# A change to a kernel

A Trainium2 kernel in Tile. Each change is traced through the code before it is run; then its result is given, and at the end why.

## The inputs

From the reference program:

~~~python
D_MODEL = 1024
BATCH = 1
SEQ = 1024
DEPTH = 1
N_META = 16
HEAD_DIM = 64
MIX_WIDTH = D_MODEL
W_A = MIX_WIDTH // 2
W_B = MIX_WIDTH - W_A
N_HEADS_A = W_A // HEAD_DIM
N_HEADS_B = W_B // HEAD_DIM
CONV_A_WIDTH = 3
CONV_B_WIDTH = 31
IN_PROJ_WIDTH = 3 * W_A + 2 * W_B
D_FF = ((8 * D_MODEL // 3 + 255) // 256) * 256
RMS_EPS = 1e-6
LN_EPS = 1e-5
kernel_name = "hybrid_shortconv_conformer_block"
_drawn_inputs = setup_inputs
def setup_inputs(seed: int = 0) -> dict:
    key = jax.random.key(seed)
    ks = jax.random.split(key, 20)
    f32 = jnp.float32
    def nrm(k, shape, scale):
        return jax.random.normal(k, shape, f32) * scale
    def gain(k, n):
        return jnp.ones((DEPTH, n), f32) + 0.05 * jax.random.normal(k, (DEPTH, n), f32)
    return {
        "x": jax.random.normal(ks[0], (BATCH, SEQ, D_MODEL), f32),
        "meta_tokens": nrm(ks[1], (N_META, D_MODEL), 1.0),
        "pre_mix_norm": gain(ks[2], D_MODEL),
        "w_in": nrm(ks[3], (DEPTH, D_MODEL, IN_PROJ_WIDTH), D_MODEL ** -0.5),
        "conv_a_w": nrm(ks[4], (DEPTH, CONV_A_WIDTH, W_A), CONV_A_WIDTH ** -0.5),
        "conv_b_w": nrm(ks[5], (DEPTH, CONV_B_WIDTH, W_B), CONV_B_WIDTH ** -0.5),
        "conv_b_bias": nrm(ks[6], (DEPTH, W_B), 0.02),
        "ln_b_gain": gain(ks[7], W_B),
        "ln_b_bias": nrm(ks[8], (DEPTH, W_B), 0.02),
        "w_out": nrm(ks[9], (DEPTH, MIX_WIDTH, D_MODEL), MIX_WIDTH ** -0.5),
        "post_mix_norm": gain(ks[10], D_MODEL),
        "pre_ffn_norm": gain(ks[11], D_MODEL),
        "w_gate": nrm(ks[12], (DEPTH, D_MODEL, D_FF), D_MODEL ** -0.5),
        "w_up": nrm(ks[13], (DEPTH, D_MODEL, D_FF), D_MODEL ** -0.5),
        "w_down": nrm(ks[14], (DEPTH, D_FF, D_MODEL), D_FF ** -0.5),
        "post_ffn_norm": gain(ks[15], D_MODEL),
    }
def setup_inputs(seed=0):
    import zlib
    import numpy as np
    out = dict(_drawn_inputs(seed))
    spreads = {}
    factors = {'conv_b_bias': 3.372, 'ln_b_bias': 6.503}
    for name, (base, spread) in spreads.items():
        noise = np.random.default_rng([zlib.crc32(name.encode()), seed]).standard_normal(out[name].shape)
        drawn = base * np.exp(spread * noise) if base else spread * noise
        out[name] = __import__('jax').numpy.asarray(drawn.astype(out[name].dtype))
    for name, factor in factors.items():
        out[name] = (out[name] * factor).astype(out[name].dtype)
    return out
~~~

## The kernel

This version passes the check below. Parts that the changes do not touch are left out, as marked.

~~~python
from contextlib import ExitStack
import concourse.bass as bass
import concourse.tile as tile
from concourse import mybir
from concourse.masks import make_identity
from concourse._compat import with_exitstack
F32 = mybir.dt.float32
F32R = mybir.dt.float32r
AF = mybir.ActivationFunctionType
ALU = mybir.AluOpType
PSUM = bass.MemoryType.PSUM
P = 128
D = 1024
SEQ = 1024
META = 16
PAD = 4
TT = PAD + META + SEQ
T3 = TT // 3
CA = 3
CB = 31
TC = SEQ + CA - 1
C3 = TC // 3
G0 = CB - 1 - META - PAD
DFF = 2816
KD = D // P
NF = DFF // P
NP = NF // 2
HALF = SEQ // 2
RMS_EPS = 1e-6
LN_EPS = 1e-5
RSCALE = -0.5
HEAD = (1, 8, 8, 8)
O_CA = 0
O_CB = O_CA + 4 * CA
O_CBB = O_CB + 4 * CB
O_LG = O_CBB + 4
O_LB = O_LG + 4
NPAR = O_LB + 4
LINE = 16
FILL = 104
NE = CB // 2 + 1
def lines(n):
    return -(-n // LINE) * LINE
@with_exitstack
def hybrid_block(ctx: ExitStack, tc: tile.TileContext, xT, x, w_first, w_in, w_out, w_gate, w_up, w_down, par, g_post, g_ffn, g_out, out):
    nc = tc.nc
    const = ctx.enter_context(tc.tile_pool(name="const", bufs=1))
    dram = ctx.enter_context(tc.tile_pool(name="dram", bufs=1, space=bass.MemoryType.DRAM))
    edge = ctx.enter_context(tc.tile_pool(name="edge", bufs=1, side="right"))
    edge.tile([P, 120], F32, name="edge")
    wp = ctx.enter_context(tc.tile_pool(name="wp", bufs=3))
    sm = ctx.enter_context(tc.tile_pool(name="sm", bufs=2))
    tp = ctx.enter_context(tc.tile_pool(name="tp", bufs=5))
    fill = ctx.enter_context(tc.tile_pool(name="fill", bufs=1))
    fill.tile([P, FILL], F32, name="fill")
    bp = ctx.enter_context(tc.tile_pool(name="bp", bufs=2))
    xs_ = ExitStack()
    xa = xs_.enter_context(tc.tile_pool(name="xa", bufs=8))
    p1 = ExitStack()
    gp = p1.enter_context(tc.tile_pool(name="gp", bufs=4))
    ct = p1.enter_context(tc.tile_pool(name="ct", bufs=2))
    fs = ExitStack()
    fp = fs.enter_context(tc.tile_pool(name="fp", bufs=1, side="right"))
    pa = ExitStack()
    aux = pa.enter_context(tc.tile_pool(name="aux", bufs=2, space=PSUM))
    px = ExitStack()
    ps1 = px.enter_context(tc.tile_pool(name="ps1", bufs=2, space=PSUM))
    order_ = ExitStack()
    order_.enter_context(tc.manual_schedule())
    ident = const.tile([P, P], F32, name="ident")
    ones = const.tile([P, P], F32R, name="ones")
    of = ones.bitcast(F32)
    nc.vector.memset(of, 1.0 / 512.0)
    pw = aux.tile([P, 512], F32, tag="a", name="warm")
    for n in (P,) * 7 + (P // 2,):
        nc.tensor.matmul(pw[:, :n], of, of[:, :n], start=True, stop=True)
    par_ = const.tile([P, lines(NPAR)], F32, name="pr")
    pr = par_[:, :NPAR]
    wsum = const.tile([P, 4, NE], F32, name="wsum")
    def big(name, dt=F32R, pool=None):
        return (pool or xg).tile([P, 4 * HALF], dt, tag="x", name=name)
    def row(pool, tag, name, n, dt=F32, **k):
        return pool.tile([P, n], dt, tag=tag, name=name, **k)
    def blocks(t):
        return t[:, : 4 * HALF].rearrange("p (a b) -> p a b", a=4)
    def mm3(o, lh, ll, rh, rl, start, stop, again=False):
        nc.tensor.matmul(o, lh, rh, start=start, stop=False, skip_group_check=again)
        nc.tensor.matmul(o, lh, rl, start=False, stop=False, skip_group_check=again)
        nc.tensor.matmul(o, ll, rh, start=False, stop=stop, skip_group_check=again)
# ... lines 90 to 92 left out
    def table(f):
        nc.scalar.activation(eps[:, 2:3], eps[:, 0:1], f)
    def rsqrt_n(ss, inv_n, e, n, name):
        v, s, t, r = (sm.tile([P, 16], F32, tag=c, name=f"{c}_{name}")[:, :n] for c in ("v", "s", "tt", "r"))
        at = eps[:, 0:1] if e == RMS_EPS else eps[:, 1:2]
        nc.scalar.activation(s, ss, AF.Abs_reciprocal_sqrt, scale=inv_n, bias=at)
        nc.vector.tensor_scalar(v, ss, inv_n, e, op0=ALU.mult, op1=ALU.add)
        nc.vector.tensor_tensor(t, s, s, op=ALU.mult)
        nc.vector.tensor_tensor(t, t, v, op=ALU.mult)
        nc.vector.scalar_tensor_tensor(r, t, 3.0, s, op0=ALU.subtract, op1=ALU.mult)
        return r
    xhb = [xa.tile([P, 2 * TT], F32R, tag="x", name=f"xh{j}").rearrange("p (a b) -> p a b", a=2) for j in range(4)]
    xlb = [xa.tile([P, 2 * TT], F32R, tag="x", name=f"xl{j}").rearrange("p (a b) -> p a b", a=2) for j in range(4)]
    xh = [xhb[k // 2][:, k % 2, :] for k in range(KD)]
    xl = [xlb[k // 2][:, k % 2, :] for k in range(KD)]
    UNITS = [(c, a) for a in range(1, 4) for c in "gv"] + [(c, a) for a in range(4) for c in "chb"]
    BASE = {"b": 0, "c": 4, "h": 8, "v": 12, "g": 16}
    raw_w, split_w = {}, {}
    def load_unit(u, cuts=(slice(0, D),)):
        ws = raw_w[u] = wp.tile([P, D], F32, tag="ws", name=f"ws_{u[0]}{u[1]}")
        for c in cuts:
            nc.sync.dma_start(ws[:, c], w_in[BASE[u[0]] + u[1]][:, c])
    def split_unit(u, eng=None):
        wh, wl = (wp.tile([P, D], F32R, tag=t, name=f"{t}_{u[0]}{u[1]}") for t in ("wh", "wl"))
        nc.scalar.copy(wh, raw_w[u])
        (eng or nc.gpsimd).tensor_tensor(wl, raw_w[u], wh.bitcast(F32), op=ALU.subtract)
        split_w[u] = [t.rearrange("p (k c) -> p k c", k=KD) for t in (wh, wl)]
    wu = {}
    def load_o(k):
        raw_w["o", k] = wp.tile([P, D], F32, tag="ws", name=f"ws_o{k}")
        nc.sync.dma_start(raw_w["o", k], w_out[k])
    def split_o(k, eng=None):
        if k in (3, 4):
            wu[k] = [held[k - 3][:, q, :] for q in range(2)]
        else:
            wu[k] = [wp.tile([P, D], F32R, tag=t, name=f"{t}_o{k}") for t in ("wh", "wl")]
        nc.scalar.copy(wu[k][0], raw_w["o", k])
        (eng or nc.vector).tensor_tensor(wu[k][1], raw_w["o", k], wu[k][0].bitcast(F32), op=ALU.subtract)
    def third(j):
        return slice(max(j * T3 - PAD, 0), (j + 1) * T3 - PAD)
    def load_x(k, cuts=(slice(None),)):
        t = row(gp, "g", f"xs{k}", G0 + TT)[:, G0 + PAD :] if k in (5, 6) else row(tp, "t", f"xs{k}", TT)[:, PAD:]
        for c in cuts:
            nc.sync.dma_start(t[:, c], xT[k][:, c])
        return t
    sa = [row(gp, "g", f"sa{j}", G0 + TT)[:, G0 + PAD :] for j in range(2)]
    def round_x(k, c=slice(None)):
        nc.scalar.activation(xh[k][:, PAD:][:, c], xs[k][:, c], AF.Copy, scale=mix[:, k : k + 1])
    def rest_x(k, c=slice(None)):
        nc.vector.scalar_tensor_tensor(xl[k][:, PAD:][:, c], xs[k][:, c], mix[:, k : k + 1], xh[k][:, PAD:][:, c].bitcast(F32), op0=ALU.mult, op1=ALU.subtract)
    def square_x(k):
        nc.scalar.activation(sa[k] if k < 2 else xs[k], xs[k], AF.Square)
    def add_x(k):
        nc.vector.tensor_tensor(sa[k % 2], sa[k % 2], xs[k], op=ALU.add)
    xs = {}
    FIRST = [("g", 0), ("v", 0), ("g", 1)]
    NU = len(FIRST) * P
    CUTS = [(0, 1), (1, 2), (2, 3), (3, 5), (5, 8)]
    raw_f = [bp.tile([P, 2 * SEQ], F32, tag="x", name=f"wf{i}") for i in range(2)]
    mix = raw_f[0][:, :KD]
    fh, fl = (fp.tile([P, KD * NU], F32R, tag=t, name=t) for t in ("fh", "fl"))
    for i, u in enumerate(FIRST):
        split_w[u] = [t.rearrange("p (k c) -> p k c", k=KD)[:, :, i * P : (i + 1) * P] for t in (fh, fl)]
    def first_raw(i):
        k0, k1 = CUTS[i]
        o = KD + k0 * NU if k0 < 5 else 0
        return raw_f[k0 // 5][:, o : o + (k1 - k0) * NU]
    def load_first(i, eng=None):
        k0, k1 = CUTS[i]
        if i:
            (eng or nc.sync).dma_start(first_raw(i), w_first[:, KD + k0 * NU : KD + k1 * NU])
        else:
            (eng or nc.sync).dma_start(raw_f[0][:, : KD + NU], w_first[:, : KD + NU])
    def split_first(i, lo=True, hi=True, eng=None):
        c = slice(CUTS[i][0] * NU, CUTS[i][1] * NU)
        if hi:
            (eng or nc.scalar.copy)(fh[:, c], first_raw(i))
        if lo:
            nc.vector.tensor_tensor(fl[:, c], first_raw(i), fh[:, c].bitcast(F32), op=ALU.subtract)
# ... lines 172 to 221 left out
    def mm_k(p, w, k, t0, n, parts):
        for j in range(parts) if isinstance(parts, int) else parts:
            ts_ = slice(t0 + j * n, t0 + (j + 1) * n)
            mm3(p[:, j, :n], w[0][:, k], w[1][:, k], xh[k][:, ts_], xl[k][:, ts_], k == 0, k == KD - 1)
    pu = {(c, 0): ps1.tile([P, 3, 512], F32, tag="p", name=f"p_{c}0") for c in "gv"}
    pg1 = aux.tile([P, 512], F32, tag="a", name="p_g1a")
    def mm_first(u, k, parts=(0, 1, 2)):
        p = pg1.rearrange("p (a b) -> p a b", a=1) if u == FIRST[2] else pu[u]
        mm_k(p, split_w[u], k, 0, T3, (0,) if u == FIRST[2] else parts)
# ... lines 231 to 243 left out
    def three(t):
        return t.rearrange("p (a b) -> p a b", a=3)
# ... lines 246 to 256 left out
    def root_x():
        ss = pu["v", 1] = ps1.tile([P, 3, 512], F32, tag="p", name="p_v1")
# ... lines 259 to 274 left out
    def gate(a):
        sg[a] = row(tp, "t", f"sg{a}", TT)
        if a == 1:
            nc.vector.tensor_tensor(sg[a][:, :T3], pg1[:, :T3], rB[:, :T3], op=ALU.mult)
        j = a == 1
        nc.vector.tensor_tensor(three(sg[a])[:, j:], pu["g", a][:, j:, :T3], rB3[:, j:], op=ALU.mult)
        nc.scalar.activation(sg[a], sg[a], AF.Sigmoid)
        nc.gpsimd.tensor_tensor(sg[a], sg[a], rB, op=ALU.mult)
    def new_g(a):
        eo = row(gp, "g", f"g{a}", G0 + TT).rearrange("p (r n) -> p r n", r=2)
        nc.gpsimd.memset(eo[:, :, : G0 // 2], 0.0)
        gpad[a] = eo[:, 0], eo[:, 1]
        return eo[:, :, G0 // 2 :]
    def value(a):
        o3 = new_g(a)
        n = T3 // 2
        for i in range(3):
            nc.vector.tensor_tensor(o3[:, :, i * n : (i + 1) * n], pu["v", a][:, i, :T3].rearrange("p (n r) -> p r n", r=2), three(sg[a])[:, i].rearrange("p (n r) -> p r n", r=2), op=ALU.mult)
    zt = [bp.tile([P, 2, SEQ], F32, tag="x", name=f"z{a}") for a in range(2)]
# ... lines 294 to 296 left out
    def halves_of(a):
        return z[a][:, :HALF], z[a][:, HALF:]
    def conv_head(a, between=None):
        if HEAD[a] > 1:
            ze, zo = halves_of(a)
            o = gpad[a][1]
            nc.scalar.activation(zo, o[:, :HALF], AF.Identity, scale=wc(a, 0), bias=pr[:, O_CBB + a : O_CBB + a + 1])
            for i in range(1, HEAD[a]):
                t = ct.tile([P, HALF], F32, tag="ct", name=f"ct{a}{i}")
                nc.scalar.activation(t, o[:, i : i + HALF], AF.Copy, scale=wc(a, i))
                nc.gpsimd.tensor_tensor(zo, zo, t, op=ALU.add)
                if between and i == 4:
                    between()
    dd = {}
    def differences(a):
        e, o = gpad[a]
        dd[a] = ct.tile([P, (G0 + TT) // 2], F32, tag="d", name=f"d{a}")
        nc.gpsimd.tensor_tensor(dd[a], e, o, op=ALU.subtract)
        nc.gpsimd.tensor_tensor(e[:, 1:], e[:, 1:], o[:, :-1], op=ALU.subtract)
    def taps(src, w, first, n, init, acc, out):
        for i in range(first, n):
            nc.vector.scalar_tensor_tensor(out if i == n - 1 else acc, src[:, i : i + HALF], w(i), init if i == first else acc, op0=ALU.mult, op1=ALU.add)
            yield
    def by_turns(*gens):
        gens = list(gens)
        while gens:
            for g in gens[:]:
                if next(g, None) is None and g.gi_frame is None:
                    gens.remove(g)
                else:
                    yield
    def conv(a):
        e, o = gpad[a]
        ze, zo = halves_of(a)
        both = aux.tile([P, 512], F32, tag="a", name=f"ac{a}")
        if HEAD[a] > 1:
            nc.scalar.copy(both, zo)
        else:
            nc.scalar.activation(both, o[:, :HALF], AF.Identity, scale=wc(a, 0), bias=pr[:, O_CBB + a : O_CBB + a + 1])
        yield from taps(o, lambda i: wc(a, i), HEAD[a], NE, both, both, both)
        ae = aux.tile([P, 512], F32, tag="a", name=f"ae{a}")
        yield from by_turns(taps(dd[a], lambda i: wb(a, 2 * i), 0, NE, both, ae, ze), taps(e[:, 1:], lambda i: wb(a, 2 * i + 1), 0, NE - 1, both, both, zo))
    def all_taps():
        for a in range(4):
            yield from conv(a)
    conv_taps = all_taps()
    def tap(n):
        for i in range(n):
            next(conv_taps, None)
    yh, yl = [None] * 8, [None] * 8
    T0 = PAD + META
    rC = r2[:, T0 - CA + 1 :]
    rS = rB[:, T0:]
    cs, cv = {}, {}
    wa = lambda a, j: pr[:, O_CA + a * CA + j : O_CA + a * CA + j + 1]
    side_of = lambda a: nc.vector if a == 3 else nc.gpsimd
    def after_c(a):
        cs[a] = row(tp, "t", f"cs{a}", TT)[:, :TC]
        nc.scalar.copy(three(cs[a]), pu["c", a][:, :, :C3])
        side_of(a).tensor_tensor(cs[a], cs[a], rC, op=ALU.mult)
    def after_h(a):
        nc.vector.tensor_tensor(three(cs[a]), pu["h", a][:, :, :C3], three(cs[a]), op=ALU.mult)
        cv[a] = row(tp, "t", f"cv{a}", TT)[:, :SEQ]
        nc.scalar.activation(cv[a], cs[a][:, 0:SEQ], AF.Copy, scale=wa(a, 0))
        for j in range(1, CA):
            u = row(tp, "t", f"u{a}{j}", TT)[:, :SEQ]
            nc.scalar.activation(u, cs[a][:, j : j + SEQ], AF.Copy, scale=wa(a, j))
            side_of(a).tensor_tensor(cv[a], cv[a], u, op=ALU.add)
        side_of(a).tensor_tensor(cv[a], cv[a], rS, op=ALU.mult)
    def after_b(a):
        yh[a], yl[a] = (yap.tile([P, SEQ], F32R, tag="y", name=f"y{c}{a}") for c in "hl")
        for q in range(2):
            s = slice(q * HALF, (q + 1) * HALF)
            nc.vector.tensor_tensor(cv[a][:, s], pu["b", a][:, q, :], cv[a][:, s], op=ALU.mult)
        nc.scalar.copy(yh[a], cv[a])
        if a < 3:
            tap(3)
            rest_y(a)
    def rest_y(a):
        nc.vector.tensor_tensor(yl[a], cv[a], yh[a].bitcast(F32), op=ALU.subtract)
    after = {"g": gate, "v": value, "c": after_c, "h": after_h, "b": after_b}
    GEO = {"g": (0, T3, 3), "v": (0, T3, 3), "c": (T0 - CA + 1, C3, 3), "h": (T0 - CA + 1, C3, 3), "b": (T0, HALF, 2)}
    LN = [(hf, a) for hf in range(2) for a in range(4)]
    hs_ = [slice(hf * HALF, (hf + 1) * HALF) for hf in range(2)]
    ln = {}
    def add_up(srcs, mids, outs):
        for q in range(3):
            for hf in range(2):
                nc.vector.tensor_tensor(outs[hf] if q == 2 else mids[hf], srcs(hf, 0) if q == 0 else mids[hf], srcs(hf, q + 1), op=ALU.add)
    def two_parts(ts, hs, ls):
        for t, h, l in zip(ts, hs, ls):
            nc.scalar.copy(h, t)
            nc.vector.tensor_tensor(l, t, h.bitcast(F32), op=ALU.subtract)
    def mean(ps, hs, ls):
        for p, h, l in zip(ps, hs, ls):
            nc.tensor.matmul(p, ones, h, start=True, stop=False)
            nc.tensor.matmul(p, ones, l, start=False, stop=True)
    def ln_sum():
        ln["zs"] = [ct.tile([P, HALF], F32, tag="ct", name=f"zs{hf}") for hf in range(2)]
        ln["sp"] = [aux.tile([P, 512], F32, tag="a", name=f"zp{hf}") for hf in range(2)]
        add_up(lambda hf, a: z[a][:, hs_[hf]], ln["sp"], ln["zs"])
        ln["zh"] = [ct.tile([P, (G0 + TT) // 2], F32R, tag="d", name=f"zh{hf}")[:, :HALF] for hf in range(2)]
        zl = row(gp, "g", "zl", G0 + TT, F32R)
        ln["zl"] = [zl[:, c] for c in hs_]
        two_parts(ln["zs"], ln["zh"], ln["zl"])
    def ln_mean():
        ln["pm"] = [aux.tile([P, 512], F32, tag="a", name=f"pm{hf}") for hf in range(2)]
# ... lines 404 to 410 left out
        ln["sp"] = [aux.tile([P, 512], F32, tag="a", name=f"qp{hf}") for hf in range(2)]
        ln["sh"], ln["sl"] = [[ct.tile([P, n], F32R, tag=t, name=f"s{c}{hf}")[:, :HALF] for hf in range(2)] for c, t, n in (("h", "d", (G0 + TT) // 2), ("l", "ct", HALF))]
        add_up(lambda hf, a: ln["sq"][hf, a], ln["sp"], [ln["sq"][hf, 0] for hf in range(2)])
        two_parts([ln["sq"][hf, 0] for hf in range(2)], ln["sh"], ln["sl"])
    def ln_var():
        ln["pv"] = [aux.tile([P, 512], F32, tag="a", name=f"pv{hf}") for hf in range(2)]
        mean(ln["pv"], ln["sh"], ln["sl"])
        for hf in range(2):
            s, s2, pv = ln["sq"][hf, 1], ln["sq"][hf, 2], ln["pv"][hf]
            nc.scalar.activation(s, pv, AF.Abs_reciprocal_sqrt, bias=eps[:, 1:2])
            nc.scalar.activation(s2, s, AF.Square)
            nc.vector.scalar_tensor_tensor(s2, pv, LN_EPS, s2, op0=ALU.add, op1=ALU.mult)
            nc.vector.scalar_tensor_tensor(pv, s2, 3.0, s, op0=ALU.subtract, op1=ALU.mult)
        table(AF.Silu)
    def ln_apply():
        for a in range(4):
            for hf in range(2):
                zz = z[a][:, hs_[hf]]
                nc.vector.scalar_tensor_tensor(zz, zz, RSCALE, ln["pv"][hf], op0=ALU.mult, op1=ALU.mult)
            nc.scalar.activation(z[a], z[a], AF.Silu, scale=pr[:, O_LG + a : O_LG + a + 1], bias=pr[:, O_LB + a : O_LB + a + 1])
    gB = {}
    def gains():
        for name, src in (("post", g_post), ("ffn", g_ffn)):
            t = row(tp, "t", f"gB_{name}", TT)[:, :D]
            nc.sync.dma_start(t, src.broadcast_to([P, D]))
            gB[name] = t
    def scale_gains():
        for t in gB.values():
            nc.scalar.mul(t, t, RSCALE)
    def start_g():
        root_x()
        nc.gpsimd.tensor_tensor(r2, rB, rB, op=ALU.mult)
        nc.vector.tensor_tensor(sg[0], sg[0], rB, op=ALU.mult)
        nc.scalar.activation(sg[0], sg[0], AF.Sigmoid)
        nc.vector.tensor_tensor(sg[0], sg[0], rB, op=ALU.mult)
        o3 = new_g(0)
        nc.vector.tensor_tensor(o3, vs.rearrange("p (n r) -> p r n", r=2), sg[0].rearrange("p (n r) -> p r n", r=2), op=ALU.mult)
        differences(0)
    def some(*fs):
        return lambda: [f() for f in fs]
    def begin(a, n, between=None):
        def f():
            differences(a)
            tap(n)
            conv_head(a, between)
        return f
    taps_ = {1: 13, 3: 14, 5: 14, 7: 16, 9: 10, 10: 16, 11: 14}
    LEAD_IN = {i: (lambda n=n: tap(n)) for i, n in taps_.items()}
    LEAD_IN.update({2: begin(1, 14), 4: begin(2, 14, lambda: split_unit(UNITS[6])), 6: some(lambda: conv_head(3), lambda: tap(14)), 8: some(lambda: differences(3), lambda: tap(14))})
    LEAD_IN.update({12: lambda: tap(40), 13: ln_sum, 16: ln_apply, 17: gains})
    AT = {(0, 2): start_g, (14, 1): ln_mean, (15, 3): ln_var}
    for i, u in enumerate(UNITS):
# ... lines 463 to 468 left out
        else:
            split_o(0, nc.gpsimd)
        if i + 2 < len(UNITS):
            load_unit(UNITS[i + 2])
        else:
            load_o(i + 2 - len(UNITS))
        if i:
            after[UNITS[i - 1][0]](UNITS[i - 1][1])
        LEAD_IN.get(i, lambda: None)()
        if u not in pu:
            pu[u] = ps1.tile([P, 3, 512], F32, tag="p", name=f"p_{u[0]}{u[1]}")
        p = pu[u]
        for k in range(KD):
            AT.get((i, k), lambda: None)()
            mm_k(p, split_w[u], k, *(GEO[u[0]] if i else (0, T3, (1, 2))))
        if i == 0:
            fs.close()
            ya = ExitStack()
            yap = ya.enter_context(tc.tile_pool(name="yap", bufs=8, side="right"))
    assert next(conv_taps, 0) == 0
    split_o(1, nc.gpsimd)
    load_o(2)
    after_b(3)
# ... lines 492 to 496 left out
    xg = ctx.enter_context(tc.tile_pool(name="xg", bufs=8, reuse_waits="tile"))
    se = ctx.enter_context(tc.tile_pool(name="se", bufs=2))
    p2 = ExitStack()
    hp = p2.enter_context(tc.tile_pool(name="hp", bufs=3))
    jp = ya.enter_context(tc.tile_pool(name="jp", bufs=2))
    banks = [ctx.enter_context(tc.tile_pool(name=f"b{i}", bufs=1, space=PSUM, reuse_waits="tile")) for i in range(8)]
    def bank(i, name):
        return banks[i].tile([P, 512], F32, tag="p", name=name)
    OUT_BANKS = [(2, 3), (7, 4), (5, 6)]
    held = [xg.tile([P, 2, D], F32R, tag="x", name=f"w_o{k}") for k in (3, 4)]
    for a in range(4):
        if a % 2 == 0:
            yb = [big(f"yb{c}{a}").rearrange("p (a b) -> p a b", a=2) for c in "hl"]
        yh[4 + a], yl[4 + a] = (t[:, a % 2, :] for t in yb)
        oh, ol = (t[4 + a].rearrange("p (n r) -> p r n", r=2) for t in (yh, yl))
        z2 = z[a].rearrange("p (r n) -> p r n", r=2)
        nc.scalar.copy(oh, z2)
# ... lines 514 to 517 left out
    hd = [dram.tile([P, D], F32, tag=f"hd{i}", name=f"hd{i}") for i in range(KD)]
    def leave_psum(i, p, s1, col):
        jk = jp.tile([P, D], F32, tag="jk", name=f"jk{i}", bufs=3)
        for q in range(2):
            d = slice(q * 512, (q + 1) * 512)
            sq = jp.tile([P, 512], F32, tag="sq", name=f"sq{i}{q}")
            nc.scalar.activation(sq, p[q], AF.Square, accum_out=s1[:, 4 * q + col : 4 * q + col + 1])
            nc.vector.tensor_tensor(jk[:, d], p[q], gB["post"][:, d], op=ALU.mult)
        return jk
    raw = {}
    def residual_x(i):
        h = hp.tile([P, D], F32, tag="h", name=f"h{i}")
        nc.sync.dma_start(h, x[i * P : (i + 1) * P, :])
        return h
    def norms(grp, left, s1, hs, between=None, first=None):
        n_ = len(grp)
        v = sm.tile([P, 16], F32, tag="s2", name=f"pm{grp[0]}")
        nc.vector.tensor_tensor(v[:, :n_], s1[:, 0:n_], s1[:, 4 : 4 + n_], op=ALU.add)
        r = rsqrt_n(v[:, :n_], 1.0 / D, RMS_EPS, n_, f"pm{grp[0]}")
        if first:
            first()
        v2 = sm.tile([P, 16], F32, tag="s2", name=f"pf{grp[0]}")
        n = {}
        for q, i in enumerate(grp):
            nc.vector.scalar_tensor_tensor(hs[i], left[i], r[:, q : q + 1], hs[i], op0=ALU.mult, op1=ALU.add)
            n[i] = row(tp, "t", f"hn{i}", TT)[:, :D]
            nc.scalar.activation(n[i], hs[i], AF.Square, accum_out=v2[:, q : q + 1])
            nc.sync.dma_start(hd[i], hs[i])
        if between:
            between()
        r = rsqrt_n(v2[:, :n_], 1.0 / D, RMS_EPS, n_, f"pf{grp[0]}")
        for q, i in enumerate(grp):
            nc.vector.scalar_tensor_tensor(n[i], hs[i], r[:, q : q + 1], gB["ffn"], op0=ALU.mult, op1=ALU.mult)
        return n
    def turn(i, n, at=(0, 1)):
        c = slice((i % 4) * P, (i % 4 + 1) * P)
        for q in range(2):
            pt = bank(at[q], f"pt{i}_{q}")
            for k in range(4):
                nc.tensor.transpose(pt[:, k * P : (k + 1) * P], n[:, (4 * q + k) * P : (4 * q + k + 1) * P], ident)
            p4 = pt.rearrange("p (a b) -> p a b", a=4)
            nc.scalar.copy(raw[q, i // 4][:, :, c], p4)
            if (q, i // 4) == (0, 0):
                nc.scalar.copy(B11[0][:, :, c], p4)
                nc.vector.tensor_tensor(B11[1][:, :, c], p4, B11[0][:, :, c].bitcast(F32), op=ALU.subtract)
    xd = {i: dram.tile([P, D], F32, tag=f"xd{i}", name=f"xd{i}") for i in range(3)}
    def send(i, n, t):
        nc.vector.transpose(t.rearrange("p (j k q) -> p j k q", j=4, k=8), n.rearrange("p (k j q) -> p j k q", k=8, j=4))
        nc.sync.dma_start(xd[i], t)
    def fetch(i, n):
        for j in range(4):
            src = xd[i].rearrange("(i r) (j x) -> j r i x", i=4, j=4)[j]
            nc.sync.dma_start(n[32 * j : 32 * j + 32].rearrange("r (i x) -> r i x", i=4), src)
    def receive(i, n):
        c = slice(i * P, (i + 1) * P)
        split4 = lambda t: t[:, :, c].rearrange("p k (i q) -> p k i q", i=4)
        for q in range(2):
            n4 = n.rearrange("p (i k q) -> p k i q", i=4, k=8)[:, 4 * q : 4 * q + 4]
            if q == 0:
                nc.scalar.copy(split4(B11[0]), n4)
                nc.vector.tensor_tensor(split4(B11[1]), n4, split4(B11[0]).bitcast(F32), op=ALU.subtract)
            nc.scalar.copy(split4(raw[q, 0]), n4)
    st = None
    free = [5, 6, 7, 4, 0, 1, 2, 3]
    def piece(name):
        return st.tile([P, 512], F32, tag="s", name=name)
    def add(o, a, b, eng=None):
        (eng or nc.vector).tensor_tensor(o, a, b, op=ALU.add)
    def sub(o, a, b, eng=None):
        (eng or nc.vector).tensor_tensor(o, a, b, op=ALU.subtract)
    def mul(o, a, b, eng=None):
        (eng or nc.vector).tensor_tensor(o, a, b, op=ALU.mult)
    n_ops = [0]
    def operand_hi(src, name, place=None):
        pool, tag = place or (wp, ("wh", "wl")[n_ops[0] % 2])
        t = pool.tile([P, 2, 512], F32R, tag=tag, name=f"op_{name}", bufs=3)
        if not place:
            n_ops[0] += 1
        nc.scalar.copy(t[:, 0, :], src)
        return t
    def halves(f, o, a, b):
        for h in range(2):
            s = slice(2 * h, 2 * h + 2)
            f(o[:, s, :], a[:, s, :], b[:, s, :])
    names = ("A11", "A12", "A22", "S1", "S2", "S3", "S4")
    gd = {n: [dram.tile([P, 2, 512], F32R, tag=f"gd{n}_{j}", name=f"gd{n}_{j}") for j in range(NP)] for n in names}
    class Pair:
        def __init__(self, j):
            self.j, self.u, self.pb, self.at, self.v = j, {}, {}, {}, {}
            if j > 2:
                for i in range(2):
                    self.load(i)
        def load(self, i, ms=(0, 1)):
            j = self.j
            for m, src in [(m, (w_gate, w_up)[m]) for m in ms]:
                if i == 1 or ((m, j % 2) == (0, 0) if j > 1 else (m, j) == (1, 1)):
                    t = row(tp, "t", f"u{j}{m}{i}", TT)[:, :D]
                else:
                    t = wp.tile([P, D], F32, tag="ws", name=f"u{j}{m}{i}")
                nc.sync.dma_start(t, src[i * NP + j])
                self.u[m, i] = t
        def a_side(self, n, m):
            a11, a12 = self.u[m, 0][:, :512], self.u[m, 0][:, 512:]
            if n not in (1, 2):
                a21, a22 = self.u[m, 1][:, :512], self.u[m, 1][:, 512:]
            if n == 1:
                s = a11
            elif n == 6:
                add(a21, a21, a22)
                sub(a11, a21, a11)
                s = a11
            elif n == 2:
                s = a12
            elif n == 5:
                s = a21
            elif n == 7:
                sub(a21, a22, a11)
                s = a21
            elif n == 3:
                sub(a12, a12, a11)
                s = a12
            else:
                s = a22
            return s
        def product(self, n, ops):
            where = {1: "x1", 2: "x1", 6: "y1", 5: "y2", 7: "x2", 4: "x2", 3: "y3"}[n]
            for m in range(2):
                if n not in (2, 4):
                    self.at[where, m] = free.pop(0)
                    self.pb[where, m] = bank(self.at[where, m], f"{where}{self.j}{m}")
                p = self.pb[where, m]
                ks = [slice(k * P, (k + 1) * P) for k in range(4)]
                if n == 6 and self.j == 0:
                    for q, (l, r) in enumerate(((0, 0), (1, 0), (0, 1))):
                        for k in range(4):
                            nc.tensor.matmul(p, ops[m][:, l, ks[k]], X[n][r][:, k, :], start=q == 0 and k == 0, stop=q == 2 and k == 3)
                    continue
                for k in range(4):
                    mm3(p, ops[m][:, 0, ks[k]], ops[m][:, 1, ks[k]], X[n][0][:, k, :], X[n][1][:, k, :], n not in (2, 4) and k == 0, k == 3, n in (2, 4))
            def left():
                for m in range(2):
                    self.leave(n, m, self.pb[where, m])
                    if n not in (1, 7):
                        free.append(self.at[where, m])
            return left
        def leave(self, n, m, p):
            v, j = self.v, self.j
            if n == 1:
                v["U2", m] = piece(f"U2{j}{m}") if j % 2 else se.tile([P, 512], F32, tag="s", name=f"U2{j}{m}")
# ... lines 667 to 675 left out
            elif n == 5:
                v["U4", m] = piece(f"U4{j}{m}")
                add(v["U4", m], p, v["U2", m])
            elif n == 7:
                v["C22", m] = piece(f"C22{j}{m}")
# ... lines 681 to 685 left out
            else:
                add(v["U2", m], p, v["U2", m])
                self.glu("U2", m)
                if m == 1 and 1 < j < NP - 1:
                    self.sums(nc.gpsimd)
        def glu(self, c, m):
            v = self.v
            if m == 0:
                nc.scalar.activation(v[c, 0], v[c, 0], AF.Silu)
            else:
                mul(v[c, 0], v[c, 0], v[c, 1], None if (self.j, c) == (NP - 1, "U2") else nc.gpsimd)
        def split(self, *names):
            for name in names:
                t, o = self.v.pop(name), gd[name][self.j]
                hi = HI[0][:, n_hi[0] % 4, :]
                n_hi[0] += 1
                nc.scalar.copy(hi, t)
                sub(t.bitcast(F32R), t, hi.bitcast(F32))
                nc.sync.dma_start(o[:, 0, :].bitcast(F32), hi.bitcast(F32))
                nc.sync.dma_start(o[:, 1, :].bitcast(F32), t)
        def sums(self, eng=None):
            v = self.v
            v["A11"], v["A12"], v["S3"], v["A22"] = v["G11"], v["U2", 0], v["U4", 0], v["C22", 0]
            v["S1"] = piece(f"GS1{self.j}")
            add(v["S1"], v["S3"], v["A22"], eng)
            sub(v["S3"], v["A11"], v["S3"], eng)
            v["S2"] = piece(f"GS2{self.j}")
            sub(v["S2"], v["S1"], v["A11"], eng)
            v["S4"] = piece(f"GS4{self.j}")
            sub(v["S4"], v["A12"], v["S2"], eng)
            for k in [k for k in v if k not in names]:
                del v[k]
    def group(grp, ks, at):
        pm = {i: [bank(b, f"po{i}{q}") for q, b in enumerate(OUT_BANKS[j])] for j, i in enumerate(grp)}
        def mm(i, k):
            c = slice(i * P, (i + 1) * P)
            for q in range(2):
                d = slice(q * 512, (q + 1) * 512)
                mm3(pm[i][q], yh[k][:, c], yl[k][:, c], wu[k][0][:, d], wu[k][1][:, d], k == ks[0], k == ks[-1])
        for s, k in enumerate(ks[:-2]):
            at.get(s, lambda: None)()
            for i in grp:
                mm(i, k)
        at.get(6, lambda: None)()
        for i in grp:
            for k in ks[-2:]:
                mm(i, k)
        s1 = sm.tile([P, 16], F32, tag="s1", name=f"s1_{grp[0]}")
        return s1, {i: leave_psum(i, pm[i], s1, q) for q, i in enumerate(grp)}
    def ahead(k=None, n=None):
        def f():
            if k is not None:
                split_o(k)
            if n is not None:
                load_o(n)
        return f
    up, middle = list(range(KD)), [5, 6, 7, 3, 4, 0, 1, 2]
    load_o(4)
    hs = {i: residual_x(i) for i in (0, 1, 2)}
    pairs = {j: Pair(j) for j in range(3)}
    s1, left = group((0, 1, 2), up, {0: ahead(3, 5), 1: ahead(4, 6), 2: lambda: [ahead(5, 7)(), scale_gains(), table(AF.Abs_reciprocal_sqrt)], 3: ahead(6, 0), 4: ahead(7, 1), 6: ahead(None, 2)})
    B11 = [blocks(big(f"B11{j}", pool=bp)) for j in "hl"]
    for q in range(2):
        raw[q, 0] = blocks(big(f"raw{q}0", F32))
    hn = norms((0, 1, 2), left, s1, hs)
    for i in range(3):
        send(i, hn[i], left[i])
    for i in range(3):
        fetch(i, hn[i])
    def turns(*grp, at=(0, 1)):
        return lambda: [turn(i, hn.pop(i), at if q else (0, 1)) for q, i in enumerate(grp)]
    def back(i):
        return lambda: receive(i, hn.pop(i))
    hs = {i: residual_x(i) for i in (3, 4, 5)}
    s1, left = group((3, 4, 5), middle, {1: ahead(0, 5), 2: ahead(1, 6), 3: lambda: [ahead(2, 7)(), back(0)()], 4: back(1), 5: back(2)})
    hn = norms((3, 4, 5), left, s1, hs)
    n_hi = [0]
    X = {1: B11}
    def t1_sum(i):
        c = slice(i * P, (i + 1) * P)
        r11, r12 = raw[0, 0], raw[0, 1]
        sub(r11[:, :, c], r12[:, :, c], r11[:, :, c])
    def t2_sum(i):
        c = slice(i * P, (i + 1) * P)
        sub(T2r[:, :, c], r22[:, :, c], r11[:, :, c])
    def t2_hi(i):
        c = slice(i * P, (i + 1) * P)
        nc.scalar.copy(X[6][0][:, :, c], T2r[:, :, c])
    def t2_lo(i):
        c = slice(i * P, (i + 1) * P)
        sub(X[6][1][:, :, c], T2r[:, :, c], X[6][0][:, :, c].bitcast(F32))
    def split_lo(o, src):
        for h in range(2):
            s = slice(2 * h, 2 * h + 2)
            sub(o[1][:, s, :], src[:, s, :], o[0][:, s, :].bitcast(F32))
    def pair(name, pools):
        return [blocks(big(f"{name}{j}", pool=p)) for j, p in zip("hl", pools)]
    def copy_hi(o, src):
        for h in range(2):
            s = slice(2 * h, 2 * h + 2)
            nc.scalar.copy(o[0][:, s, :], src[:, s, :])
    order = [(j, n) for n in (1, 2, 6, 5, 7, 3, 4) for j in range(2)]
    order += [(j, n) for j in range(2, NP) for n in (1, 6, 2, 5, 7, 3, 4)]
    made, sums = {}, {}
    LEAD = 2
    def a_side(s, *places):
        if s >= len(order) or s in made:
            return
        j, n = order[s]
        if j > 1 and n == 1 and j + 1 < NP:
            pairs[j + 1] = Pair(j + 1)
        src = sums.pop(s, None) or [pairs[j].a_side(n, m) for m in range(2)]
        t = [operand_hi(src[m], f"{n}_{j}{m}", places[m] if places else None) for m in range(2)]
        for m in range(2):
            sub(t[m][:, 1, :], src[m], t[m][:, 0, :].bitcast(F32))
        made[s] = t
    def pairs_load():
        split_o(7)
        pairs[1].load(0, (0,))
    def early():
        for q in range(2):
            raw[q, 1] = blocks(big(f"raw{q}1", F32))
        turns(4, 5, at=(5, 6))()
        pairs[1].load(0, (1,))
        for i in range(2):
            t1_sum(i)
        a_side(0)
        a_side(1, (hp, "h"), (jp, "jk"))
    hs = {i: residual_x(i) for i in (6, 7)}
    s1, left = group((6, 7), up, {1: ahead(5), 2: lambda: [split_o(6), pairs[0].load(0)], 3: pairs_load, 5: turns(3), 6: early})
    r11, r21, r12, r22 = raw[0, 0], raw[1, 0], raw[0, 1], raw[1, 1]
    X[2] = pair("B21", (None, None))
    T2r = blocks(big("T2r", F32))
    results = {s: pairs[order[s][0]].product(order[s][1], made.pop(s)) for s in range(2)}
    def between():
        pairs[0].load(1)
        results[0]()
        split_lo(X[2], r21)
        a_side(2)
    hn = norms((6, 7), left, s1, hs, between, lambda: copy_hi(X[2], r21))
    del left, hs
    table(AF.Silu)
    ya.close()
    p2.close()
    rp = ctx.enter_context(tc.tile_pool(name="rp", bufs=5, side="right", reuse_waits="tile"))
    st = ctx.enter_context(tc.tile_pool(name="st", bufs=11, reuse_waits="tile"))
    X[6] = pair("T2", (rp, rp))
    a_side(3)
    for f in (t2_sum, t2_hi, t2_lo):
        for i in range(2):
            f(i)
    def t1():
        X[5] = pair("T1", (None, rp))
        copy_hi(X[5], r11)
        split_lo(X[5], r11)
    def t3():
        halves(sub, r12, r22, r12)
        X[7] = pair("T3", (rp, None))
        T4.append(blocks(big("T4l")))
        copy_hi(X[7], r12)
        split_lo(X[7], r12)
    def b22():
        T4.append(blocks(big("T4h")))
        X[3] = pair("B22", (rp, None))
        copy_hi(X[3], r22)
        split_lo(X[3], r22)
    def t4():
        l, h = T4
        X[4] = h, l
        halves(sub, r21, r21, T2r)
        copy_hi(X[4], r21)
        split_lo(X[4], r21)
        HI.append(blocks(big("HI")))
    HI, T4 = [], []
    WB = {}
    last_gain = []
    def load_b(b, g):
        n_ = min(4, NP - 4 * g)
        pool = {(0, 0): bp, (0, 1): bp, (0, 2): rp, (1, 0): rp, (2, 1): rp, (2, 2): rp, (3, 1): rp}.get((b, g))
        t = WB[b, g] = blocks(big(f"wb{b}{g}", F32, pool))
        src = w_down[4 * g : 4 * g + n_, :, b // 2, b % 2 * 512 : (b % 2 + 1) * 512]
        for k in range(n_) if b == 0 else (slice(0, n_),):
            nc.sync.dma_start(t[:, k, :], src[k]) if b == 0 else nc.scalar.dma_start(t[:, k, :], src.rearrange("j p c -> p j c"))
    def load_pair(j, i):
        return lambda: pairs[j].load(i)
# ... lines 871 to 875 left out
    def load(n, an, j, tag):
        if (n, j) not in loads:
            if n == 4 and j >= NP - 2:
                if not late_a:
                    late_a.append(blocks(big("a4")))
                k = 2 * (j - NP + 2)
                loads[n, j] = late_a[0][:, k : k + 2, :]
            else:
                loads[n, j] = wp.tile([P, 2, 512], F32R, tag=tag, name=f"a{n}_{j}")
            nc.gpsimd.dma_start(loads[n, j], gd[an][j])
    for s, (j, n) in enumerate(order):
        if s < 2:
            continue
        done = pairs[j].product(n, made.pop(s))
        if s == 2:
            results.pop(1)()
            turns(6, 7, at=(2, 3))()
            sums[4] = [pairs[0].a_side(6, m) for m in range(2)]
        if s == len(order) - 1:
            load(1, "A11", 2, "ws")
            load(1, "A11", 3, "wh")
        results.pop(s - 1, lambda: None)()
        if s == 2:
            for f in (t1_sum, t2_sum):
                for i in range(2, 4):
                    f(i)
            a_side(4)
            for f in (t2_hi, t2_lo):
                for i in range(2, 4):
                    f(i)
        if s == len(order) - 3:
            for q in range(2):
                load(1, "A11", q, "ws")
        for f in extra.get(s, ()):
            f()
        a_side(s + LEAD)
        if s in (13, 16):
            pairs[s == 16].sums()
        if s in first_splits:
            pairs[first_splits[s][0]].split(*first_splits[s][1:])
        elif j > 2:
            pairs[j - 1].split(*later_splits.get(n, ()))
        if (j, n) == (NP - 1, 2):
            last_gain.append(row(tp, "t", "gB_out", TT)[:, :D])
            nc.scalar.dma_start(last_gain[0], g_out.broadcast_to([P, D]))
        if j == NP - 1:
            for b, g in {6: ((0, 0), (0, 1)), 2: ((0, 2),), 5: ((1, 0),), 7: ((1, 1),)}.get(n, ()):
                load_b(b, g)
        results[s] = last = done
# ... lines 925 to 927 left out
    hold = {}
    def keep(n, pool):
        if n not in hold:
            hold[n] = blocks(big(n, F32, pool))
        return hold[n]
    free += [i for i in range(8) if i not in free]
    QX = [bank(free[i], f"qx{i}") for i in range(4)]
    QY = [bank(free[4 + i], f"qy{i}") for i in range(4)]
    ssq = [[sm.tile([P, 16], F32, tag="sp", name=f"sp{t}{dh}", bufs=4) for dh in range(2)] for t in range(2)]
    def squares(i, dh, src):
        jk = piece(f"jo{i}{dh}")
        nc.scalar.activation(jk, src, AF.Square, accum_out=ssq[i // 4][dh][:, i % 4 : i % 4 + 1])
    hr = {}
    def residual(ti):
        hr[ti] = row(tp, "t", f"hr{ti}", TT)[:, :D]
        (nc.scalar if ti < 4 else nc.sync).dma_start(hr[ti], hd[ti])
    def scale(ti, r, y, q):
        dq = slice(q * 512, (q + 1) * 512)
        nc.vector.scalar_tensor_tensor(y, y, r, hr[ti][:, dq], op0=ALU.mult, op1=ALU.add)
        nc.sync.dma_start(out[ti * P : (ti + 1) * P, dq], y)
    def use_b(b, g):
        for j in range(4 * g, min(4 * g + 4, NP)):
            wd[j][b] = WB[b, g][:, j % 4, :]
    work, made = [], {}
    later_b = {3: (1, 2), 12: (2, 0), 14: (2, 1), 16: (2, 2), 19: (3, 0), 21: (3, 1), 23: (3, 2)}
    def down(n, an, bside, banks, begin, leave, held=2):
        for j in range(NP - held):
            work.append([n, j, an, bside, [(banks[i], i, j, begin and j == 0, False, not begin, None) for i in range(4)]])
        for j in range(NP - held, NP - 1):
            work.append([n, j, an, bside, []])
        work.append([n, NP - 1, an, bside, [(banks[i], i, j, False, j == NP - 1, not begin, leave) for i in range(4) for j in range(NP - held, NP)]])
    AHEAD = 4
    def load_step(s):
        if s < len(work):
            n, j, an = work[s][:3]
            load(n, an, j, ("ws", "wh")[s // 3 % 2])
    ready = {}
    def bsum(s):
        if s < len(work):
            ready[s] = work[s][3](work[s][1])
    def sides(s):
        bsum(s + 1)
        if s < len(work):
            n, j = work[s][:2]
            b = ready.pop(s)
            if (n, j) not in made:
                side(n, j, b)
    def side(n, j, b):
        if n == 4 and j >= NP - 6:
            k = j - NP + 6
            if k % 2 == 0:
                late_b.append(blocks(big(f"db{n}_{j}", pool=(bp, bp, rp)[k // 2])))
            t = late_b[-1][:, k % 2 * 2 : k % 2 * 2 + 2, :]
        else:
            t = wp.tile([P, 2, 512], F32R, tag="wl", name=f"db{n}_{j}")
        nc.scalar.copy(t[:, 0, :], b)
        sub(t[:, 1, :], b, t[:, 0, :].bitcast(F32))
        made[n, j] = t
    late_b = []
    def run():
        bsum(0)
        for s in range(LEAD):
            sides(s)
        todo = []
        for s, (n, j_, _, _, mms) in enumerate(work):
            for bank_, i, j, b, e, again, leave in mms:
                c = slice(i * P, (i + 1) * P)
                oa, ob = loads[n, j], made[n, j]
                mm3(bank_, oa[:, 0, c], oa[:, 1, c], ob[:, 0, :], ob[:, 1, :], b, e, again)
                if e and leave:
                    todo.append(lambda f=leave, i=i, b=bank_: f(i, b))
            load_step(s + AHEAD)
            if s in later_b:
# ... lines 1001 to 1033 left out
    after = []
    def in_place(f, o, a, b):
        def made(j):
            f(wd[j][o], wd[j][a], wd[j][b])
            return wd[j][o]
        return made
    def leave5(i, p):
        nc.scalar.copy(keep("E5", None)[:, i, :], p)
    def leave1(i, p):
        nc.scalar.copy(keep("E1", None)[:, i, :], p)
    def leave2(i, p):
        squares(i, 0, p)
        mul(keep("D11", None)[:, i, :], p, g0)
    def leave6(i, p):
        E1, E5 = hold["E1"], hold["E5"]
        add(E1[:, i, :], p, E1[:, i, :])
        sub(E5[:, i, :], E1[:, i, :], E5[:, i, :])
    def leave7(i, p):
        t = keep("D22", None)[:, i, :]
        add(t, p, hold["E1"][:, i, :])
        add(p, p, hold["E5"][:, i, :])
        squares(4 + i, 1, t)
        return lambda: mul(t, t, g1)
    def finish3():
        tot = sm.tile([P, 16], F32, tag="tot", name="tot0")
        add(tot[:, :4], ssq[0][0][:, :4], ssq[0][1][:, :4])
        r = rsqrt_n(tot[:, :4], 1.0 / D, RMS_EPS, 4, "out0")
        def one(ti):
            for q, t in enumerate(("D11", "E1")):
                scale(ti, r[:, ti : ti + 1], hold[t][:, ti, :], q)
            residual(4 + ti)
        after.extend([lambda ti=ti: one(ti) for ti in range(4)])
    def leave3(i, p):
        t = hold["E1"][:, i, :]
        add(t, p, t)
        squares(i, 1, t)
        if i == 3:
            after.append(finish3)
        return lambda: mul(t, t, g1)
    def finish4(rest):
        for f in rest:
            f()
        known = sm.tile([P, 16], F32, tag="tot", name="known")
        nc.vector.tensor_scalar(known[:, :4], ssq[1][1][:, :4], 1.0 / D, RMS_EPS, op0=ALU.mult, op1=ALU.add)
        for i in range(4):
            p, y, c = QX[i], hold["E5"][:, i, :], slice(i, i + 1)
            squares(4 + i, 0, p)
            v, s, t, r = (sm.tile([P, 16], F32, tag=n, name=f"{n}_out{4 + i}")[:, :1] for n in ("v", "s", "tt", "r"))
# ... lines 1082 to 1101 left out
_OUT = (1, SEQ, D)
def kernel(**inputs):
# ... lines 1104 to 1107 left out
    def cols(v, n):
        v = v.reshape(-1, n, P)
        return np.transpose(v, (2, 1, 0)).reshape(P, -1)
# ... lines 1111 to 1122 left out
    def units(w, n):
        return w.reshape(KD, P, n, P).transpose(2, 1, 0, 3).reshape(n, P, D)
    w_in_u = units(a["w_in"][0], 20)
    first = np.stack([w_in_u[u].reshape(P, KD, P) for u in (16, 12, 17)], axis=2).reshape(P, -1)
# ... lines 1127 to 1142 left out
    args = [nc.dram_tensor(k, v.shape, mybir.dt.from_np(v.dtype), kind="ExternalInput").ap() for k, v in arrays.items()]
    args.append(nc.dram_tensor("out", (SEQ, D), F32, kind="ExternalOutput").ap())
# ... lines 1145 to 1149 left out
~~~

## The check

Each version is built for the chip and then run in the instruction-level simulator with its race detector on. The run must end, and the outputs must be finite and agree with the reference within bounds. A version can fail by a data race, a semaphore race, a deadlock, NaN or inf, wrong values, a read of memory that it has not written, or a refusal by the build. The simulator fills memory that was never written with NaN and refuses most reads of bytes that still belong to an earlier tile. Tile gives a tile its slot at its first write; tiles of one tag take their slots in the order in which the code first writes them, while other ready work may be reordered; a deadlock over slots is found when the kernel is built.

## Change 1, to the kernel above

~~~diff
--- before.py
+++ after.py
@@ -364,7 +364,8 @@
             side_of(a).tensor_tensor(cv[a], cv[a], u, op=ALU.add)
         side_of(a).tensor_tensor(cv[a], cv[a], rS, op=ALU.mult)
     def after_b(a):
-        yh[a], yl[a] = (yap.tile([P, SEQ], F32R, tag="y", name=f"y{c}{a}") for c in "hl")
+        y = big(f"y{a}", pool=rp)
+        yh[a], yl[a] = y[:, :SEQ], y[:, SEQ:]
         for q in range(2):
             s = slice(q * HALF, (q + 1) * HALF)
             nc.vector.tensor_tensor(cv[a][:, s], pu["b", a][:, q, :], cv[a][:, s], op=ALU.mult)
@@ -484,7 +485,7 @@
         if i == 0:
             fs.close()
             ya = ExitStack()
-            yap = ya.enter_context(tc.tile_pool(name="yap", bufs=8, side="right"))
+            rp = ctx.enter_context(tc.tile_pool(name="rp", bufs=4, side="right", reuse_waits="tile"))
     assert next(conv_taps, 0) == 0
     split_o(1, nc.gpsimd)
     load_o(2)
@@ -529,13 +530,11 @@
         h = hp.tile([P, D], F32, tag="h", name=f"h{i}")
         nc.sync.dma_start(h, x[i * P : (i + 1) * P, :])
         return h
-    def norms(grp, left, s1, hs, between=None, first=None):
+    def norms(grp, left, s1, hs, between=None):
         n_ = len(grp)
         v = sm.tile([P, 16], F32, tag="s2", name=f"pm{grp[0]}")
         nc.vector.tensor_tensor(v[:, :n_], s1[:, 0:n_], s1[:, 4 : 4 + n_], op=ALU.add)
         r = rsqrt_n(v[:, :n_], 1.0 / D, RMS_EPS, n_, f"pm{grp[0]}")
-        if first:
-            first()
         v2 = sm.tile([P, 16], F32, tag="s2", name=f"pf{grp[0]}")
         n = {}
         for q, i in enumerate(grp):
@@ -693,7 +692,7 @@
             if m == 0:
                 nc.scalar.activation(v[c, 0], v[c, 0], AF.Silu)
             else:
-                mul(v[c, 0], v[c, 0], v[c, 1], None if (self.j, c) == (NP - 1, "U2") else nc.gpsimd)
+                mul(v[c, 0], v[c, 0], v[c, 1], None if self.j < 2 or (self.j, c) == (NP - 1, "U2") else nc.gpsimd)
         def split(self, *names):
             for name in names:
                 t, o = self.v.pop(name), gd[name][self.j]
@@ -786,19 +785,23 @@
             nc.scalar.copy(o[0][:, s, :], src[:, s, :])
     order = [(j, n) for n in (1, 2, 6, 5, 7, 3, 4) for j in range(2)]
     order += [(j, n) for j in range(2, NP) for n in (1, 6, 2, 5, 7, 3, 4)]
-    made, sums = {}, {}
+    made, high, sums = {}, {}, {}
     LEAD = 2
-    def a_side(s, *places):
+    def a_high(s, *places):
         if s >= len(order) or s in made:
             return
         j, n = order[s]
         if j > 1 and n == 1 and j + 1 < NP:
             pairs[j + 1] = Pair(j + 1)
         src = sums.pop(s, None) or [pairs[j].a_side(n, m) for m in range(2)]
-        t = [operand_hi(src[m], f"{n}_{j}{m}", places[m] if places else None) for m in range(2)]
-        for m in range(2):
-            sub(t[m][:, 1, :], src[m], t[m][:, 0, :].bitcast(F32))
-        made[s] = t
+        made[s] = [operand_hi(src[m], f"{n}_{j}{m}", places[m] if places else None) for m in range(2)]
+        high[s] = src
+    def a_low(s):
+        for m, src in enumerate(high.pop(s, ())):
+            sub(made[s][m][:, 1, :], src, made[s][m][:, 0, :].bitcast(F32))
+    def a_side(s, *places):
+        a_high(s, *places)
+        a_low(s)
     def pairs_load():
         split_o(7)
         pairs[1].load(0, (0,))
@@ -807,29 +810,30 @@
             raw[q, 1] = blocks(big(f"raw{q}1", F32))
         turns(4, 5, at=(5, 6))()
         pairs[1].load(0, (1,))
+        a_side(0)
+        a_side(1, (hp, "h"), (jp, "jk"))
+        X[2] = pair("B21", (rp, rp))
+        copy_hi(X[2], raw[1, 0])
+        split_lo(X[2], raw[1, 0])
         for i in range(2):
             t1_sum(i)
-        a_side(0)
-        a_side(1, (hp, "h"), (jp, "jk"))
     hs = {i: residual_x(i) for i in (6, 7)}
     s1, left = group((6, 7), up, {1: ahead(5), 2: lambda: [split_o(6), pairs[0].load(0)], 3: pairs_load, 5: turns(3), 6: early})
     r11, r21, r12, r22 = raw[0, 0], raw[1, 0], raw[0, 1], raw[1, 1]
-    X[2] = pair("B21", (None, None))
     T2r = blocks(big("T2r", F32))
     results = {s: pairs[order[s][0]].product(order[s][1], made.pop(s)) for s in range(2)}
     def between():
         pairs[0].load(1)
         results[0]()
-        split_lo(X[2], r21)
         a_side(2)
-    hn = norms((6, 7), left, s1, hs, between, lambda: copy_hi(X[2], r21))
+    hn = norms((6, 7), left, s1, hs, between)
     del left, hs
     table(AF.Silu)
     ya.close()
     p2.close()
-    rp = ctx.enter_context(tc.tile_pool(name="rp", bufs=5, side="right", reuse_waits="tile"))
+    rq = ctx.enter_context(tc.tile_pool(name="rq", bufs=1, side="right", reuse_waits="tile"))
     st = ctx.enter_context(tc.tile_pool(name="st", bufs=11, reuse_waits="tile"))
-    X[6] = pair("T2", (rp, rp))
+    X[6] = pair("T2", (rq, None))
     a_side(3)
     for f in (t2_sum, t2_hi, t2_lo):
         for i in range(2):
@@ -846,7 +850,7 @@
         split_lo(X[7], r12)
     def b22():
         T4.append(blocks(big("T4h")))
-        X[3] = pair("B22", (rp, None))
+        X[3] = pair("B22", (None, None))
         copy_hi(X[3], r22)
         split_lo(X[3], r22)
     def t4():
@@ -861,7 +865,7 @@
     last_gain = []
     def load_b(b, g):
         n_ = min(4, NP - 4 * g)
-        pool = {(0, 0): bp, (0, 1): bp, (0, 2): rp, (1, 0): rp, (2, 1): rp, (2, 2): rp, (3, 1): rp}.get((b, g))
+        pool = {(0, 0): bp, (0, 1): bp, (0, 2): rq, (1, 0): rp, (2, 1): rp, (2, 2): rp, (3, 1): rp}.get((b, g))
         t = WB[b, g] = blocks(big(f"wb{b}{g}", F32, pool))
         src = w_down[4 * g : 4 * g + n_, :, b // 2, b % 2 * 512 : (b % 2 + 1) * 512]
         for k in range(n_) if b == 0 else (slice(0, n_),):
@@ -894,6 +898,8 @@
         if s == len(order) - 1:
             load(1, "A11", 2, "ws")
             load(1, "A11", 3, "wh")
+        if s > 2:
+            a_high(s + LEAD)
         results.pop(s - 1, lambda: None)()
         if s == 2:
             for f in (t1_sum, t2_sum):
@@ -908,7 +914,7 @@
                 load(1, "A11", q, "ws")
         for f in extra.get(s, ()):
             f()
-        a_side(s + LEAD)
+        a_low(s + LEAD)
         if s in (13, 16):
             pairs[s == 16].sums()
         if s in first_splits:
~~~

### Trace

1. Hunks in diff order.
- `after_b`: one `rp` tile of 8 KiB, tag "x", replaces two `yap` tiles; halves `y[:, :SEQ]` and `y[:, SEQ:]`.
- At `i == 0`: `rp` (4 bufs, right side, held by `ctx`) replaces `yap` (8 bufs).
- `norms`: `first` goes.
- `glu`: pairs 0 and 1 multiply on VectorE.
- `a_side` becomes `a_high` + `a_low`, with a dict `high`.
- `early`: B21 is built there in `rp`; `t1_sum` moves last.
- B21 leaves `between` and `norms`.
- `rq` (1 buf, right) opens where the old `rp` opened; T2 takes `(rq, None)`.
- B22 takes `(None, None)`.
- `load_b` (0, 2) goes to `rq`.
- The main loop calls `a_high(s + LEAD)` before the leave of s-1, and `a_low` at the old place.

2. Space. `yap` was 8 × 4096 = 32768 bytes; `rp` is 4 × 8192 = 32768. Later the old `rp` was 5 × 8192 = 40960; now 32768 + 8192 = 40960. The right side holds `edge`, `rp`, `rq`, stacked in opening order, and `ya.close()` now drops only `jp`. No growth anywhere.

3. Names. `after_b` reads `rp` and first runs well after `i == 0`, which assigns it. `early` uses `copy_hi`, `split_lo`, `pair` and `X`, all defined above the group (6, 7) call. `big` evaluates `pool or xg`; `bp` goes through the same form before this, and `xg` need not exist when `rp` is passed. No use of `yap` remains in the printed lines.

4. Does B21 overwrite a live y tile? Group (6, 7) has `ks = up`, so the loop issues k = 0..5 and then calls `at.get(6)`, which is `early`. The y tiles are `yh[0..3]`, so their last matmuls (i = 6, 7 with k ≤ 3) stand before `early`. B21h and B21l need two of four released slots, and Tile makes the ScalarE copy wait for those matmul reads. The remaining matmuls, k = 6 and 7, read `yb` tiles in `xg`. Nothing live is lost.

5. Is `raw[1, 0]` complete when `early` reads it? Blocks 0..2 come from `receive(0..2)` in group (3, 4, 5), and block 3 from `turns(3)` at step 5 of group (6, 7), whose `turn` writes `raw[q, i // 4]`. All four blocks are written before step 6. `t1_sum` alters only `raw[0, 0]`, so its move does not touch r21, and B11 has its own tiles.

6. The `xg` slots, 8 in all. After group (6, 7): four raws and T2r make 5; `yb` and `held` are finished. T2l makes 6, T1h 7, T3l 8 at most. In `b22` two tiles are now first written instead of one. By then r11 is dead after `t1` and r12 after `t3`, leaving r21, r22, T2r, T2l, T1h, T3l = 6, plus B22h and B22l = 8. In `t4`, r22 is dead, and T2r dies with `halves(sub, r21, r21, T2r)`, so T4h and T4l fit: r21, T2l, T1h, T3l, B22h, B22l, T4h, T4l = 8. HI takes r21's slot. The placement of these calls in `extra` is left out; the count assumes t1, t3, b22, t4, the order in which the products need them.

7. Suppose slots were handed out strictly in turn. B22l would then be due r21's slot, read again in `t4`. In the earlier version B22l would also have fallen to r21 by that rule (T3l on r11, B22l on r21), and that version builds, so slots come from what is released. This suspicion falls.

8. `rp` in the main loop: B21h, B21l, T1l, T3h fill four. At the last pair, (1, 0) loads at n = 5, after the n = 2 product, the last reader of B21, has been issued: a slot is free. (0, 2) in `rq` loads at n = 2, after product 6, the last reader of T2h. (1, 1) in `xg` at n = 7 finds T2l and T1h free.

9. End phase. `side` still takes `(bp, bp, rp)[k // 2]`, its third tile at n = 4, j = 9. `rp` then holds (1, 0), (2, 1), (2, 2), (3, 1), all four slots, while (0, 2), formerly in `rp` and dead about then, is in `rq`. Is any of the four dead? Block 1 (B12) enters only the n = 5 and n = 7 sums and block 3 (B22) the n = 3 operand at the latest; `leave7`, `leave3` and `finish4` suggest n = 4 is last. So (1, 0) should be released, as products read the copies in `made`. The list of `down` calls is left out, so this rests on the Winograd form rather than on a seen line.

10. `a_high` / `a_low`. s = 2: `a_side(4)` runs whole in the `s == 2` block; `a_low(4)` then pops `()`. s = 3: `a_high(5)` does pair 1's n = 6 sums in place and the ScalarE copies; `a_low(5)` fills `[:, 1, :]` in the same trip, before `product(5)` at s = 5. Middle trip s = 20: same pattern for 22. Last, s = len - 1: `a_high` returns on the range check, `a_low` pops `()`. Every low half is written before its product.

11. Does anything between the two calls spoil `src`? The leave writes `st`/`se` pieces, and a load into a slot of `u` must wait for that tile's last reader, `a_low`. VectorE does not wait for such a load there, so no cycle appears. Operand tags have 3 bufs: trip s's copy replaces the operands of s-1, whose product is issued.

12. Does the earlier `a_high` need a tile loaded in `extra[s]` of the same trip? `a_high(5)` needs `pairs[1].load(1)`, which must sit in `extra[2]` or before; `a_high(14)` at s = 12 needs `pairs[2].load(0)`. The `extra` table is left out. Pair 1's t tiles can be asked for once `turns(6, 7)` has run in s = 2, before `extra[2]`, so an early enough place exists. `Pair(3)` now precedes `extra[12]`, yet pairs 2 and 3 need 3 + 2 = 5 "t" and 1 + 2 = 3 "ws" slots, exactly what exists.

13. `glu` on VectorE: two SBUF pieces in, all 128 partitions from partition 0, fp32. Legal, and ordered by Tile.

14. Weighing. No printed line shows a fault. The riskiest new access is B21 written over y0 and y1 inside group (6, 7), closed by `for s, k in enumerate(ks[:-2])` having issued every k ≤ 5 first. The residual doubt is the unseen `extra` table and the `down` order, which could give a missing load or a slot deadlock. The forecast is a pass.

Verdict before the run: it passes the check (chance of passing: 77 in 100).

### Result

The version passed the check. It also gave the right result on a Trainium2 chip.

## Why change 1 passed

A near version deadlocked:

~~~text
DeadlockException: Deadlock detected!
Tile u200_3520 (needed by I-3521, InstDMACopy from kernel.py::616) is waiting for a slot of tag 't' of pool 'tp' (bufs=5); all of that tag's slots are held by u001_3124, u011_3126, u101_3242, u110_2990, u111_3244.
Tile T1l_3317 (needed by I-3320, InstTensorTensor from kernel.py::586) is waiting for a slot of tag 'x' of pool 'rp' (bufs=4); all of that tag's slots are held by B21h_3004, B21l_3005, T2h_3158, T2l_3159.
If the tiles on a line above must be live at the same time, raise bufs= for their tag or give some of them another tag.
  line 1148, in kernel: with tile.TileContext(nc, schedule_with_timeline_sim=True) as tc:
~~~

From that version to this one:

~~~diff
--- before.py
+++ after.py
@@ -834,5 +834,5 @@
     rq = ctx.enter_context(tc.tile_pool(name="rq", bufs=1, side="right", reuse_waits="tile"))
     st = ctx.enter_context(tc.tile_pool(name="st", bufs=11, reuse_waits="tile"))
-    X[6] = pair("T2", (rp, rp))
+    X[6] = pair("T2", (rq, None))
     a_side(3)
     for f in (t2_sum, t2_hi, t2_lo):
@@ -845,23 +845,26 @@
     def t3():
         halves(sub, r12, r22, r12)
-        X[7] = [blocks(big("T3h", pool=rp)), X[6][0]]
+        X[7] = pair("T3", (rp, None))
+        T4.append(blocks(big("T4l")))
         copy_hi(X[7], r12)
         split_lo(X[7], r12)
     def b22():
-        X[3] = [blocks(big("B22h", pool=rp)), X[5][0]]
+        T4.append(blocks(big("T4h")))
+        X[3] = pair("B22", (None, None))
         copy_hi(X[3], r22)
         split_lo(X[3], r22)
     def t4():
-        X[4] = X[6]
+        l, h = T4
+        X[4] = h, l
         halves(sub, r21, r21, T2r)
         copy_hi(X[4], r21)
         split_lo(X[4], r21)
         HI.append(blocks(big("HI")))
-    HI = []
+    HI, T4 = [], []
     WB = {}
     last_gain = []
     def load_b(b, g):
         n_ = min(4, NP - 4 * g)
-        pool = {(0, 0): bp, (0, 1): bp, (0, 2): rp, (1, 0): rq, (2, 1): rp, (2, 2): rp, (3, 1): rp}.get((b, g))
+        pool = {(0, 0): bp, (0, 1): bp, (0, 2): rq, (1, 0): rp, (2, 1): rp, (2, 2): rp, (3, 1): rp}.get((b, g))
         t = WB[b, g] = blocks(big(f"wb{b}{g}", F32, pool))
         src = w_down[4 * g : 4 * g + n_, :, b // 2, b % 2 * 512 : (b % 2 + 1) * 512]
@@ -980,5 +983,5 @@
             k = j - NP + 6
             if k % 2 == 0:
-                late_b.append(blocks(big(f"db{n}_{j}", pool=(bp, bp, rq)[k // 2])))
+                late_b.append(blocks(big(f"db{n}_{j}", pool=(bp, bp, rp)[k // 2])))
             t = late_b[-1][:, k % 2 * 2 : k % 2 * 2 + 2, :]
         else:
~~~

The easiest place to break is the four-slot `rp` pool. `order` runs `n == 2` for every pair up to the last, so `X[2]` (B21h, B21l) keeps two slots almost to the end of the products. T1l and T3h, also read by every later pair, take the other two. That is exactly four, and `X[6] = pair("T2", (rq, None))` makes it fit by putting T2 elsewhere.

The near version wrote `pair("T2", (rp, rp))`. Its message names the result: T1l waits for tag 'x' of 'rp' (bufs=4), held by B21h, B21l, T2h and T2l. B21 and T2 are both read again by pairs 2 and later, whose products stand behind the `n == 5` products that need T1l. The other line, u200 waiting in 'tp', is likely downstream: pairs 0 and 1 hold the five slots and cannot finish. The rule, from the message and the slot facts stated with the check: tiles of one tag of a pool that are live together must not outnumber that tag's bufs.

T2l, T3l, B22h, B22l, T4h and T4l then go to `xg`, where r11, r12, r22, T2r and r21 die in time to keep the count at eight. The near version's `X[7] = [..., X[6][0]]` would also have overwritten T2h while later pairs still need it (not run: the build stopped first).

The trace in hindsight. Step 8 decided it: "B21h, B21l, T1l, T3h fill four", with B21 held until the last pair's n = 2 product. Step 6 closed the matching count in `xg`, eight at the peak. 

Step 14 called B21 over the y tiles the riskiest access; the near run shows the slot count in `rp` was the tighter place, though step 8 had already closed it. Steps 6 and 12 rested on the left-out `extra` table, step 9 on the left-out `down` calls, and step 7 inferred the slot policy from the earlier version building. The clean build and check settle that no load was missing and no slot cycle arose there; the chip run separately gave the right result.

To carry over. When operands move into a smaller shared pool, list for each tile the last pair that reads it, and check that the tiles of its tag still needed by later pairs, with the new tile counted in, never outnumber the tag's bufs at the next first write.
